# A change to a kernel

A Trainium2 kernel in Tile. Each change is traced through the code before it is run; then its result is given, and at the end why.

## The inputs

From the reference program:

~~~python
D_MODEL = 1024
BATCH = 1
SEQ = 512
DEPTH = 2
PLE_DIM = 256
HEAD_DIM = 64
DA_HEADS = 4
DA_V = 2 * HEAD_DIM
DA_QK = DA_HEADS * 2 * HEAD_DIM
DA_WIDTH = DA_HEADS * DA_V
MLA_HEADS = 8
MLA_NOPE = 64
MLA_ROPE = 32
MLA_V = 64
MLA_Q_RANK = 256
MLA_KV_RANK = 128
MLA_WIDTH = MLA_HEADS * MLA_V
SW_HEADS = 8
SW_KV_HEADS = 2
SW_GROUP = SW_HEADS // SW_KV_HEADS
SW_WINDOW = 128
SW_WIDTH = SW_HEADS * HEAD_DIM
N_BRANCHES = 3
REL_BUCKETS = 32
REL_MAX_DIST = 128
BIAS_HEADS = DA_HEADS + SW_HEADS
Q_BLOCK = 128
ROPE_THETA = 10000.0
EPS = 1e-6
NEG = -1e30
IN_SIZES = (DA_QK, DA_QK, DA_WIDTH, DA_WIDTH,
            MLA_Q_RANK, MLA_KV_RANK, MLA_ROPE, MLA_WIDTH,
            SW_HEADS * HEAD_DIM, SW_KV_HEADS * HEAD_DIM, SW_KV_HEADS * HEAD_DIM, SW_WIDTH,
            N_BRANCHES * D_MODEL)
IN_TOTAL = sum(IN_SIZES)
N_A_LAYERS = DEPTH // 2
N_B_LAYERS = DEPTH - N_A_LAYERS
RMS_EPS = 1e-6
RET_HEADS = D_MODEL // 256
RET_QK_DIM = D_MODEL // RET_HEADS
RET_CHUNK = 128
def setup_inputs(seed=0):
    out = dict(first_inputs(seed))
    for name, value in second_inputs(seed + 1).items():
        if name != "x":
            out[name + "_2"] = value
    return out
def setup_inputs(seed=0):
    import zlib
    import numpy as np
    out = dict(_drawn_inputs(seed))
    spreads = {}
    factors = {'mla_q_norm': 3.226,
     'sw_sinks': 3.552,
     'ret_gn_gain_2': 4.827,
     'kv_norm_2': 5.278,
     'norm_mix_post_2': 4.051,
     'norm_ffn_pre_2': 3.164,
     'norm_ffn_post_2': 4.727,
     'ffn_conv_b_2': 4.657}
    for name, (base, spread) in spreads.items():
        noise = np.random.default_rng([zlib.crc32(name.encode()), seed]).standard_normal(out[name].shape)
        drawn = base * np.exp(spread * noise) if base else spread * noise
        out[name] = __import__('jax').numpy.asarray(drawn.astype(out[name].dtype))
    for name, factor in factors.items():
        out[name] = (out[name] * factor).astype(out[name].dtype)
    return out
~~~

## The kernel

This version passes the check below. Parts that the changes do not touch are left out, as marked.

~~~python
import math
import heapq
import itertools
from contextlib import ExitStack
import numpy as np
import concourse.bass as bass
import concourse.tile as tile
from concourse import mybir
F32 = mybir.dt.float32
F32R = mybir.dt.float32r
I32 = mybir.dt.int32
AF = mybir.ActivationFunctionType
ALU = mybir.AluOpType
AX = mybir.AxisListType
S = 512
D = 1024
BIG = 1e30
EPS = 1e-6
DFF = 2816
SWAP16 = [(i + 16) % 32 for i in range(32)]
LAT = dict(
    ba=4000, ca=1300, fa=9000, pa=4000, bb=3800, cb=1500, fb=3000, pb=3000, bc=3000, cc=1300, fc=3000, pc=2500,
# ... lines 23 to 25 left out
PAIRS = np.concatenate([np.arange(64 * h, 64 * h + 64) for j in range(4) for h in (j, j + 4)])
# ... lines 27 to 53 left out
        for nm in ("w_br_a", "w_br_b", "w_br_c", "w_out", "w_ple_gate", "w_ple_proj"):
# ... lines 55 to 77 left out
ROWS = {
# ... lines 79 to 82 left out
KU = 4
def weight_plan():
    plan, off = {}, 0
    for key, parts in weight_slabs():
        nkt = ROWS[parts[0][0][0]] // 128
        cols = sum(len(c) for _, c in parts)
        units = []
        for k0 in range(0, nkt, KU):
            nk = min(KU, nkt - k0)
            units.append((off, k0, nk, cols))
            off += 128 * nk * cols
        plan[key] = units
    return plan, off
# ... lines 96 to 100 left out
        for (nm, l), cols in parts:
# ... lines 102 to 111 left out
def t5_bucket(n):
    n = np.maximum(n, 0)
    nf = np.maximum(n, 1).astype(np.float32)
    large = 16 + (np.log(nf / np.float32(16)) / np.float32(math.log(8.0)) * np.float32(16)).astype(np.int32)
    return np.where(n < 16, n, np.minimum(large, 31))
# ... lines 117 to 152 left out
SMALL = [
# ... lines 154 to 158 left out
    for nm in SMALL:
# ... lines 160 to 170 left out
    for nm, a in constants().items():
        arrays["c_" + nm] = np.ascontiguousarray(a)
    return arrays
class Units:
    def __init__(self, net, key, pool=None):
        self.net, self.key, self.pool = net, key, pool
        self.plan = net.plan[key]
        self.nkt = self.plan[-1][1] + self.plan[-1][2]
        self.cols = self.plan[0][3]
        self.scale = net.gain_cols(key, self.cols)
        self.t = {}
    def __getitem__(self, k):
        if k not in self.t:
# ... lines 184 to 188 left out
            raw = net.raw_p.tile([128, 1024], F32, tag="raw", name="raw")[:, 0:n * cols]
# ... lines 190 to 192 left out
            for i in range(n):
                hi = (self.pool or net.w_p).tile([128, 512], F32R, tag="whi", name="whi", bufs=8)[:, 0:cols]
                lo = (self.pool or net.w_p).tile([128, 512], F32R, tag="wlo", name="wlo", bufs=8)[:, 0:cols]
# ... lines 196 to 208 left out
class Net:
    def __init__(self, nc, tc, A, ctx):
        self.nc, self.tc, self.A, self.ctx = nc, tc, A, ctx
        self.plan, _ = weight_plan()
        pool = lambda name, bufs, **kw: ctx.enter_context(tc.tile_pool(name=name, bufs=bufs, **kw))
        self.per = pool("per", 1)
        self.raw_p = pool("raw", 2)
        self.w_p = pool("w", 8)
        self.ps = pool("ps", 1, space=bass.MemoryType.PSUM)
        self.dram = pool("dram", 1, space=bass.MemoryType.DRAM)
        self.sm = pool("sm", 3)
        self.hT = self.per.tile([128, 8, S], F32R, name="hThi")
        self.lT = self.per.tile([128, 8, S], F32R, name="hTlo")
        self.ident = self.per.tile([128, 128], F32, name="ident")
        nc.sync.dma_start(out=self.ident, in_=A["c_ident"])
        self.mhalf = self.per.tile([128, 4], F32, name="mhalf")
        nc.gpsimd.memset(self.mhalf, -0.5)
        self.gains = self.per.tile([128, 11, 8], F32, name="gains")
# ... lines 227 to 231 left out
    def gain_cols(self, key, cols):
        if key.startswith("dkq"):
            return [(0, 256, 6), (256, 512, 3)]
        for pre, g in (("dv", 6), ("up0", 4), ("up1", 5), ("rqk", 2), ("rv", 2), ("rg", 2)):
            if key.startswith(pre):
                return [(0, cols, g)]
        if key[:2] in ("qb", "kv"):
            return [(0, cols, (7 if key[0] == "q" else 9) + int(key[-1]))]
        if key[:-1] in ("av", "az", "aq", "ak", "b", "bz", "cq", "ckv", "cz") or key[0] == "g":
            return [(0, cols, int(key[1]) if key[0] == "g" else int(key[-1]))]
    def adv(self, ns):
        self.clock += ns
    def later(self, ns, fn, ev=None):
        self.seq += 1
        heapq.heappush(self.heap, (self.clock + ns, self.seq, fn, ev))
    def pop(self):
        due, _, fn, ev = heapq.heappop(self.heap)
        self.clock = max(self.clock, due)
        fn()
        if ev is not None:
            self.events.add(ev)
    def tick(self):
        while self.heap and self.heap[0][0] <= self.clock:
            self.pop()
    def need(self, *evs):
        for ev in evs:
            while ev not in self.events:
                self.pop()
    def drain(self):
        while self.heap:
            self.pop()
    def run(self, *gens):
        for g in gens:
            for _ in g:
                self.tick()
# ... lines 267 to 270 left out
        def done():
            fly[0] -= 1
# ... lines 273 to 284 left out
    def pool(self, name, bufs=1):
        return self.tc.tile_pool(name=name, bufs=bufs, reuse_waits="tile")
    def mm(self):
        return self.ps.tile([128, 512], F32, tag="mm", name="mm", bufs=4)
    def sc(self):
        return self.ps.tile([128, 512], F32, tag="sc", name="sc", bufs=3)
    def ob(self):
        return self.ps.tile([128, 512], F32, tag="ob", name="ob", bufs=1)
    def first(self):
        return self.per.tile([128, 4, 512], F32, tag="first", name="first", bufs=1)
    def small(self, n, tag, bufs=None):
        return self.sm.tile([128, n], F32, tag=tag, name=tag, bufs=bufs)
    def mm3(self, out, a, b, start, stop):
        mm = self.nc.tensor.matmul
        mm(out, a[0], b[0], start=start, stop=False)
        mm(out, a[0], b[1], start=False, stop=False)
        mm(out, a[1], b[0], start=False, stop=stop)
        self.adv(3 * (max(107.0, out.shape[1] / 2.4) + 2.5))
    def mm4(self, out, a, b, start=True, stop=True):
        self.nc.tensor.matmul(out, a, b, start=start, stop=stop)
        self.adv(max(216.0, 4 * out.shape[1] / 2.4))
    def tr(self, out, in_):
        self.nc.tensor.transpose(out, in_, self.ident)
        self.adv(110)
    def proj_n(self, key, x, evac, c0=0, c1=None, units=None, mode="pair", ready=None):
        u = units or Units(self, key)
        c1 = u.cols if c1 is None else c1
        groups = ((0, 1), (2, 3)) if mode == "pair" else ((0,), (1,), (2,), (3,))
        for grp in groups:
            if ready:
                self.need(*[ready + (b,) for b in grp])
            pss = [self.mm()[:, 0:c1 - c0] for _ in grp]
            for k in range(u.nkt):
                hi, lo = u[k]
                for b, ps in zip(grp, pss):
                    self.mm3(ps, x(k, b), (hi[:, c0:c1], lo[:, c0:c1]), k == 0, k == u.nkt - 1)
                    if k == u.nkt - 1:
                        evac(b, ps)
                yield
    def proj_n_long(self, key, x, evac, tail=6, ready=None, other=False):
# ... lines 325 to 333 left out
        for b in range(4):
# ... lines 335 to 337 left out
            evac(b, pss[b])
    def proj_t(self, key, x, evac, m0=0, m1=None, units=None, ready=None, halves=1):
        u = units or Units(self, key)
        m1 = u.cols if m1 is None else m1
        ms = list(range(m0, m1, 128))
        if halves == 2:
            groups = [(ms, 0, 256), (ms, 256, 512)]
        else:
            groups = [(ms[i:i + 2], 0, S) for i in range(0, len(ms), 2)]
        pss = {}
        for grp, ta, tb in groups:
            if ready:
                self.need(*[ready + (b,) for b in range(ta // 128, tb // 128)])
            for m in grp:
                if m not in pss:
                    pss[m] = self.mm()
            for k in range(u.nkt):
                hi, lo = u[k]
                for m in grp:
                    mc = min(128, m1 - m)
                    self.mm3(pss[m][0:mc, ta:tb], (hi[:, m:m + mc], lo[:, m:m + mc]), x(k, ta, tb),
                             k == 0, k == u.nkt - 1)
                    if k == u.nkt - 1 and tb == S:
                        evac((m - m0) // 128, pss[m][0:mc, :])
                yield
    @staticmethod
    def xn(pair):
        h, l = pair
        return lambda k, b: (h[:, k, 128 * b:128 * b + 128], l[:, k, 128 * b:128 * b + 128])
    @staticmethod
    def xt(pair):
        h, l = pair
        return lambda k, a, b: (h[:, k, a:b], l[:, k, a:b])
    def rstd(self, ssq, n, count, more=None):
        nc = self.nc
        a, y = self.small(n, f"rs_a{n}"), self.small(n, f"rs_y{n}")
        if more is None:
            nc.gpsimd.tensor_scalar(a, ssq, 1.0 / count, EPS, op0=ALU.mult, op1=ALU.add)
        else:
            nc.gpsimd.tensor_scalar(a, ssq, more, 1.0 / count, op0=ALU.add, op1=ALU.mult)
        nc.gpsimd.tensor_tensor(out=y, in0=a, in1=self.mhalf[:, 0:n], op=ALU.pow)
        return y
# ... lines 380 to 392 left out
    def to_hT(self, src, b, scale=None):
        for j in range(2):
            self.split_t(src[:, 512 * j:512 * j + 512], self.hT[:, 4 * j:4 * j + 4, 128 * b:128 * b + 128],
                         self.lT[:, 4 * j:4 * j + 4, 128 * b:128 * b + 128], scale=scale)
    def sumsq(self, src, junk, tag, bufs=None):
        s = self.small(1, tag, bufs)
        self.nc.scalar.activation(junk, src, AF.Square, accum_out=s)
        return s
    def norm_h(self, pool, x, hbufs=2):
        h = pool.tile([128, D], F32, tag="h", name="h", bufs=hbufs)
        r = self.rstd(self.sumsq(x, h, "ssq"), 1, D)
        self.nc.scalar.activation(h, x, AF.Copy, scale=r)
        return h
    def new_x(self, name):
        return [self.dram.tile([128, D], F32, name=f"{name}_{b}") for b in range(4)]
    def sq(self, ps, tag, bufs=None):
        junk = self.per.tile([128, 512], mybir.dt.bfloat16, tag="junk", name="junk", bufs=1)
        return self.sumsq(ps, junk, tag, bufs)
    def tail0(self, gain):
        m0 = self.first()
        gpost = self.per.tile([128, D], F32, tag="gpost", name="gpost", bufs=1)
        self.nc.sync.dma_start(out=gpost, in_=gain.partition_broadcast(128))
        ss = {}
        def ev(b, ps):
            ss[b] = self.sq(ps, "ss0", bufs=8)
            self.nc.vector.tensor_tensor(out=m0[:, b, :], in0=ps, in1=gpost[:, 0:512], op=ALU.mult)
            self.nc.gpsimd.tensor_scalar(ss[b], ss[b], D * EPS, None, op0=ALU.add)
        return (m0, ss, gpost), ev
    def tail1(self, P, half, gen, xs, xo, nxt, keep=None):
        nc = self.nc
        m0, ss, gpost = half
        def ev(b, ps):
            s1 = self.sq(ps, "ss1")
            xb = P.tile([128, D], F32, tag="xb", name="xb", bufs=2) if keep is None else keep[b]
            nc.gpsimd.dma_start(out=xb, in_=xs[b])
            r = self.rstd(s1, 1, D, ss[b])
            t = P.tile([128, 512], F32, tag="t", name="t", bufs=2)
            nc.vector.tensor_tensor(out=t, in0=ps, in1=gpost[:, 512:], op=ALU.mult)
            for src, c0 in ((m0[:, b, :], 0), (t, 512)):
                xv = xb[:, c0:c0 + 512]
                nc.vector.scalar_tensor_tensor(out=xv, in0=src, scalar=r, in1=xv, op0=ALU.mult, op1=ALU.add)
                if xo is not None:
                    nc.gpsimd.dma_start(out=xo[b][:, c0:c0 + 512], in_=xv)
            nxt(b, xb)
        self.run(gen(ev))
    def norm_next(self, P, ev, delay, hbufs=2):
        def f(b, x):
            h = self.norm_h(P, x, hbufs)
            self.later(delay, lambda: self.to_hT(h, b), ev=(ev, b))
        return f
    def first_n(self, key, ev, pool=None, units=None):
        t = self.first()
        self.run(self.proj_n(key, self.xn((self.hT, self.lT)), lambda b, ps: self.nc.scalar.copy(t[:, b, :], ps),
                             units=units or Units(self, key, pool), mode="tok", ready=(ev,)))
        return t
    def softmax_rows(self, ps, t, bias, nm, den, init=3 * BIG):
        nc = self.nc
        nc.vector.tensor_tensor_reduce(out=t, in0=ps, in1=bias, scale=1.0, scalar=init,
                                       op0=ALU.add, op1=ALU.min, accum_out=nm)
        nc.scalar.activation(t, t, AF.Exp, bias=nm, scale=-1.0, accum_out=den)
    def w4(self, P):
        return P.tile([128, 512], F32, tag="w4", name="w4", bufs=4)
    def st(self, P, bufs=4):
        return P.tile([128, 512], F32, tag="s", name="s", bufs=bufs)
    def copy(self, out, in_):
        self.flip ^= 1
        if self.flip:
            self.nc.scalar.copy(out, in_)
        else:
            self.nc.vector.tensor_copy(out, in_)
    def transposed(self, P, blocks):
        tp = self.sc()
        for j, t in enumerate(blocks):
            self.tr(tp[:, 128 * j:128 * j + 128], t)
        pt = self.w4(P)
        self.copy(pt[:, 0:128 * len(blocks)], tp[:, 0:128 * len(blocks)])
        return pt
    def pv_pair(self, o, n, pt, v):
        for kb in range(n):
            for s in range(2):
                self.nc.tensor.matmul(o[64 * s:64 * s + 64, :], v(s, kb), pt(s, kb), start=kb == 0, stop=kb == n - 1)
            self.adv(269)
    def finish_t(self, P, o, r, z, gh, gl, ev, delay):
        nc = self.nc
        m = r.shape[1]
        n = 128 * m
        wb, u = self.w4(P)[:, 0:n], self.w4(P)[:, 0:n]
        nc.scalar.activation(wb.rearrange("p (m s e) -> p m s e", m=m, s=2),
                             r.unsqueeze(3).to_broadcast([128, m, 2, 64]), AF.Copy)
        uv = u.rearrange("p (m t) -> p m t", m=m)
        nc.vector.tensor_tensor(out=uv, in0=o, in1=z, op=ALU.mult)
        def f():
            rb = self.sc()[:, 0:n]
            for j in range(m):
                self.tr(rb[:, 128 * j:128 * j + 128], wb[:, 128 * j:128 * j + 128])
            nc.vector.tensor_tensor(out=u, in0=rb, in1=u, op=ALU.mult)
            nc.scalar.activation(gh, uv, AF.Copy)
            nc.gpsimd.tensor_tensor(out=gl, in0=uv, in1=gh.bitcast(F32), op=ALU.subtract)
        self.later(delay, f, ev=ev)
    def biases(self, p):
        nc, A = self.nc, self.A
        tab = p.tile([32, 12], F32, name="tab")
        nc.sync.dma_start(out=tab, in_=A["rel_bias"])
        self.nb = []
        for nm, h0, n, w, c0 in (("da", 0, 4, 512, 0), ("sw", 4, 8, 128, 128)):
            oh = p.tile([32, w], F32, name=f"oh{nm}")
            nc.sync.dma_start(out=oh, in_=A[f"c_oh_{nm}"])
            len_ = 640 if nm == "da" else 384
            v = p.tile([128, n, len_], F32, name=f"v{nm}")
            nc.gpsimd.memset(v, BIG)
            per = 512 // w
            for j in range(0, n, per):
                ps = self.mm()
                for i in range(per):
                    self.mm4(ps[:, w * i:w * i + w], tab[:, h0 + j + i:h0 + j + i + 1].to_broadcast([32, 128]), oh)
                nc.vector.tensor_scalar(v[:, j:j + per, c0:c0 + w], ps.rearrange("p (h c) -> p h c", h=per), -1.0, None,
                                        op0=ALU.mult)
            row = len_ + 1
            d = self.dram.tile([n, 128 * row], F32, name=f"nb{nm}")
            ap = d[:, :]
            nc.gpsimd.dma_start(out=bass.AP(ap.tensor, ap.offset, [[row, 128], [128 * row, n], [1, len_]]), in_=v)
            self.nb.append(bass.AP(ap.tensor, ap.offset + 127, [[len_, 128], [128 * row, n], [1, len_ - 128]]))
    def setup_rope(self, pool):
        nc, A = self.nc, self.A
        cs = pool.tile([128, S], F32, name="ropec")
        sn = pool.tile([128, S], F32, name="ropes")
        with self.pool("rsetup") as p:
            pi = p.tile([128, S], I32, name="pi")
            nc.sync.dma_start(out=pi, in_=A["positions"].rearrange("o s -> (o s)").partition_broadcast(128))
            iv = p.tile([128, 1], F32, name="iv")
            sg = p.tile([128, 1], F32, name="sg")
            nc.sync.dma_start(out=iv, in_=A["c_invf"])
            nc.sync.dma_start(out=sg, in_=A["c_sgn"])
            ang = p.tile([128, S], F32, name="ang")
            nc.vector.tensor_copy(ang, pi)
            nc.vector.tensor_scalar(ang, ang, iv, None, op0=ALU.mult)
            k = p.tile([128, S], F32, name="k")
            r = p.tile([128, S], F32, name="r")
            RND = 12582912.0
            nc.vector.tensor_scalar(k, ang, 1.0 / (2 * math.pi), RND, op0=ALU.mult, op1=ALU.add)
            nc.vector.tensor_scalar(k, k, RND, None, op0=ALU.subtract)
            rest, cur = 2 * math.pi, ang
            for bits in (5, 13, 21, None):
                part = rest if bits is None else math.floor(rest * 2 ** bits) / 2 ** bits
                rest -= part
                nc.vector.scalar_tensor_tensor(out=r, in0=k, scalar=-part, in1=cur, op0=ALU.mult, op1=ALU.add)
                cur = r
            lim = 3.1415925
            t = p.tile([128, S], F32, name="t")
            nc.vector.tensor_scalar(t, r, lim, -lim, op0=ALU.min, op1=ALU.max)
            nc.scalar.activation(sn, t, AF.Sin)
            nc.vector.tensor_scalar(sn, sn, sg, None, op0=ALU.mult)
            t2 = p.tile([128, S], F32, name="t2")
            nc.vector.tensor_scalar(t2, r, math.pi / 2, -2 * math.pi, op0=ALU.is_gt, op1=ALU.mult)
            nc.vector.scalar_tensor_tensor(out=t2, in0=r, scalar=math.pi / 2, in1=t2, op0=ALU.add, op1=ALU.add)
            nc.vector.tensor_scalar(t2, t2, lim, -lim, op0=ALU.min, op1=ALU.max)
            nc.scalar.activation(cs, t2, AF.Sin)
        return cs, sn
    def lam(self, P, l):
        nc = self.nc
        lam_init = 0.8 - 0.6 * math.exp(-0.3 * l)
        lamt = P.tile([128, 256], F32, name="lamt")
        nc.sync.dma_start(out=lamt, in_=self.A["da_lambda"][l].rearrange("a d -> (a d)").partition_broadcast(128))
        lp = P.tile([128, 2, 64], F32, name="lp")
# ... lines 557 to 564 left out
        return nlam
    def silu2(self, ps, out, P):
        th = self.w4(P)
        self.nc.scalar.activation(th, ps, AF.Tanh, scale=0.5)
        self.nc.vector.scalar_tensor_tensor(out=out, in0=th, scalar=1.0, in1=ps, op0=ALU.add, op1=ALU.mult)
    def gate(self, l, j, s, P):
        sig = P.tile([128, 4, 512], F32, tag="sig", name="sig", bufs=2)
        g = self.proj_n(f"g{l}_{2 * j + s}", self.xn((self.hT, self.lT)),
                        lambda b, ps: self.nc.scalar.activation(sig[:, b, :], ps, AF.Tanh, scale=0.5))
        return sig, g
    def branch(self, l, j, s, sig, pair, y, mode="pair", ready=None):
        nc = self.nc
        def ev(b, ps):
            yv = y[:, b, 512 * s:512 * s + 512]
            if j == 0:
                nc.vector.scalar_tensor_tensor(out=yv, in0=sig[:, b, :], scalar=1.0, in1=ps, op0=ALU.add, op1=ALU.mult)
            else:
                nc.vector.scalar_tensor_tensor(out=sig[:, b, :], in0=sig[:, b, :], scalar=1.0, in1=ps,
                                               op0=ALU.add, op1=ALU.mult)
                nc.gpsimd.tensor_tensor(out=yv, in0=yv, in1=sig[:, b, :], op=ALU.add)
            if j == 2 and s == 1:
                self.later(LAT["y"], lambda: self.to_hT(y[:, b, :], b, scale=0.25), ev=(f"y{l}", b))
        return self.proj_n(f"w_br_{'abc'[j]}{l}_{s}", self.xn(pair), ev, mode=mode, ready=ready)
    def finish_a(self, g, r, z, pair, i, ev):
        nc = self.nc
        gv = g.rearrange("p (h e) -> p h e", h=4)
        nc.vector.tensor_tensor(out=gv, in0=gv, in1=r.unsqueeze(2).to_broadcast([128, 4, 128]), op=ALU.mult)
        nc.gpsimd.tensor_tensor(out=g, in0=g, in1=z, op=ALU.mult)
        gh, gl = pair
        self.later(LAT["fa"], lambda: self.split_t(g, gh[:, :, 128 * i:128 * i + 128], gl[:, :, 128 * i:128 * i + 128]),
                   ev=ev)
    def start(self, xs):
        nc = self.nc
        with self.pool("n0") as P:
            self.biases(P)
            u = Units(self, "av0")
            x, h = [], []
            for b in range(4):
                x.append(P.tile([128, D], F32, name=f"x{b}"))
                nc.sync.dma_start(out=x[b], in_=xs[b])
                if b < 2:
                    u[4 * b], u[4 * b + 2]
            for b in range(4):
                h.append(self.norm_h(P, x[b], 4))
                self.later(3000 * b, lambda b=b: self.to_hT(h[b], b), ev=("h0", b))
            return self.first_n("av0", "h0", units=u)
    def block1(self, l, rope, v):
        nc, A = self.nc, self.A
        h = (self.hT, self.lT)
        hn, ht = self.xn(h), self.xt(h)
        lam_init = 0.8 - 0.6 * math.exp(-0.3 * l)
        with self.pool(f"lam{l}") as P:
            nlam = self.lam(P, l)
        stack = ExitStack()
        P = stack.enter_context(self.pool(f"att{l}"))
        qk = lambda shape: P.tile(shape, F32, tag="qk", name="qk", bufs=4)
        vt = self.first
        zt = lambda: P.tile([128, 4, 512], F32, tag="z", name="z", bufs=1)
        gt = lambda: tuple(P.tile([128, 4, 512], F32R, tag=t, name=t, bufs=1) for t in ("gh", "gl"))
        def bias_t(src, n, heads=1):
            t = P.tile([128, 2048], F32, tag="bias", name="bias", bufs=1)[:, 0:n]
            t = t.rearrange("p (h c) -> p h c", h=heads) if heads > 1 else t
            nc.sync.dma_start(out=t, in_=src)
            return t
        gsub = P.tile([128, 128], F32, name="gsub")
        nc.sync.dma_start(out=gsub, in_=A["da_subln"][l].partition_broadcast(128))
        nc.vector.tensor_scalar(gsub, gsub, 1.0 - lam_init, None, op0=ALU.mult)
        sink = self.small(8, "sink", 2)
        nc.sync.dma_start(out=sink, in_=A["sw_sinks"][l].partition_broadcast(128))
        nsink = self.small(8, "nsink", 2)
        nc.vector.tensor_scalar(nsink, sink, -1.0, None, op0=ALU.mult)
        q, k = qk([128, 4, 512]), qk([128, 4, 512])
        self.run(self.proj_t(f"aq{l}", ht, lambda m, ps: nc.scalar.mul(q[:, m, :], ps, -0.125)))
        self.run(self.proj_t(f"ak{l}", ht, lambda m, ps: nc.scalar.copy(k[:, m, :], ps)))
        z = zt()
        def ev_az(b, ps):
            self.silu2(ps, z[:, b, :], P)
            zv = z[:, b, :].rearrange("p (h e) -> p h e", h=4)
            nc.gpsimd.tensor_tensor(out=zv, in0=zv, in1=gsub.unsqueeze(1).to_broadcast([128, 4, 128]), op=ALU.mult)
        self.run(self.proj_n(f"az{l}", hn, ev_az))
        nb = bias_t(self.nb[0], 2048, 4)
# ... lines 646 to 650 left out
                items.append(self.item_a(P, q, k, v, z, nb, nlam, ga, i, hd, hold, f"ga{l}"))
        lat = P.tile([128, 6, 512], F32R, tag="y", name="lat", bufs=1)
        bh, bl = lat[:, 0:3], lat[:, 3:6]
        krt = P.tile([128, 512], F32, name="krt")
        cs, sn = rope
        def ev_b(b, ps):
            g = self.w4(P)
            ss = self.small(2, "ss2")
            nc.scalar.activation(g[:, 0:256], ps[:, 0:256], AF.Square, accum_out=ss[:, 0:1])
            nc.scalar.activation(g[:, 256:384], ps[:, 256:384], AF.Square, accum_out=ss[:, 1:2])
            nc.vector.tensor_scalar(ss[:, 1:2], ss[:, 1:2], 2.0, None, op0=ALU.mult)
            r = self.rstd(ss, 2, 256)
            nc.scalar.activation(g[:, 0:256], ps[:, 0:256], AF.Copy, scale=r[:, 0:1])
            nc.scalar.activation(g[:, 256:384], ps[:, 256:384], AF.Copy, scale=r[:, 1:2])
            nc.vector.tensor_copy(g[:, 384:416], ps[:, 384:416])
            def tr():
                tp = self.sc()
                tok = slice(128 * b, 128 * b + 128)
                for j in range(3):
                    self.tr(tp[:, 128 * j:128 * j + 128], g[:, 128 * j:128 * j + 128])
                self.tr(tp[0:32, 384:512], g[:, 384:416])
                tv = tp[:, 0:384].rearrange("p (j t) -> p j t", j=3)
                nc.scalar.activation(bh[:, :, tok], tv, AF.Copy)
                nc.vector.tensor_tensor(out=bl[:, :, tok], in0=tv, in1=bh[:, :, tok].bitcast(F32), op=ALU.subtract)
                t1, t2 = [self.w4(P)[0:32, 0:128] for _ in range(2)]
                nc.vector.tensor_tensor(out=t1, in0=tp[0:32, 384:512], in1=cs[0:32, tok], op=ALU.mult)
                nc.vector.stream_shuffle(t2, tp[0:32, 384:512], SWAP16)
                nc.gpsimd.tensor_tensor(out=t2, in0=t2, in1=sn[0:32, tok], op=ALU.mult)
                nc.gpsimd.tensor_tensor(out=krt[64:96, tok], in0=t1, in1=t2, op=ALU.add)
            self.later(LAT["lat"], tr, ev=(f"lat{l}", b))
        def fill_a():
            yield from self.proj_n(f"b{l}", hn, ev_b)
            for s in range(2):
                sig, g = self.gate(l, 0, s, P)
                sigs.append(sig)
                yield from g
# ... lines 687 to 690 left out
        v = vt()
        kv = (bh[:, 2:3], bl[:, 2:3])
        self.run(self.proj_n(f"kvv{l}", self.xn(kv), lambda b, ps: self.copy(v[:, b, :], ps)))
        qh, kh = [qk([128, 4, 512]), qk([128, 4, 512])], [qk([128, 4, 512]), qk([128, 4, 512])]
        bt, kvt = self.xt((bh, bl)), self.xt(kv)
        def ev_nope(dst, eng):
            def f(m, ps):
                for s in range(2):
                    d = dst[m // 2][0:64, 2 * (m % 2) + s, :]
                    if eng:
                        nc.vector.tensor_copy(d, ps[64 * s:64 * s + 64, :])
                    else:
                        nc.scalar.copy(d, ps[64 * s:64 * s + 64, :])
            return f
        def ev_rope(m, ps):
            t, sh = self.w4(P), self.w4(P)
            nc.vector.stream_shuffle(sh, ps, SWAP16)
            nc.vector.tensor_tensor(out=t, in0=ps, in1=cs, op=ALU.mult)
            nc.gpsimd.tensor_tensor(out=sh, in0=sh, in1=sn, op=ALU.mult)
            for hd in range(4):
                pr = slice(32 * hd, 32 * hd + 32)
                nc.vector.tensor_tensor(out=qh[m][64:96, hd, :], in0=t[pr], in1=sh[pr], op=ALU.add)
        self.run(self.proj_t(f"qbn{l}", bt, ev_nope(qh, 0)))
        self.run(self.proj_t(f"qbr{l}", bt, ev_rope))
        self.run(self.proj_t(f"kvk{l}", kvt, ev_nope(kh, 1)))
        for hf in range(2):
            nc.gpsimd.tensor_copy(kh[hf][64:96, :, :], krt[64:96].unsqueeze(1).to_broadcast([32, 4, 512]))
        z = zt()
        self.run(self.proj_t(f"bz{l}", ht, lambda m, ps: self.silu2(ps, z[:, m, :], P)))
        y = P.tile([128, 4, D], F32, tag="y", name="y", bufs=1)
        self.need(*[(f"ga{l}", i) for i in range(4)])
        causal = bias_t(A["c_causal"], 512)
        self.run(self.branch(l, 0, 0, sigs[0], ga, y), self.branch(l, 0, 1, sigs[1], ga, y))
        gb = gt()
        items = []
        for hf in range(2):
            for i in range(4):
                hold = {}
                for hp in range(2):
                    items.append(self.item_b(P, qh[hf], kh[hf], v, z, causal, gb, hf, i, hp, hold, f"gb{l}"))
        sigs = []
        def fill_b():
            for s in range(2):
                sig, g = self.gate(l, 1, s, P)
                sigs.append(sig)
                yield from g
        rest = self.mix(items, fill_b(), pace=LAT["pb"])
        self.run(rest)
        v = vt()
        q, k = qk([128, 4, 512]), qk([128, 512])
        self.run(self.proj_t(f"cq{l}", ht, lambda m, ps: nc.scalar.mul(q[:, m, :], ps, -0.125)))
        def ev_ckv(b, ps):
            t = self.w4(P)
            nc.vector.tensor_copy(t[:, 0:128], ps[:, 0:128])
            nc.scalar.copy(v[:, b, 0:128], ps[:, 128:256])
            def f():
                tp = self.sc()[:, 0:128]
                self.tr(tp, t[:, 0:128])
                nc.vector.tensor_copy(k[:, 128 * b:128 * b + 128], tp)
            self.later(LAT["ck"], f, ev=(f"ck{l}", b))
# ... lines 751 to 764 left out
        def fill_c():
            for s in range(2):
                sig, g = self.gate(l, 2, s, P)
                sigs.append(sig)
                yield from g
# ... lines 770 to 773 left out
        self.run(self.branch(l, 2, 1, sigs[1], gc, y, mode="tok"))
# ... lines 775 to 778 left out
    def item_a(self, P, q, k, v, z, nb, nlam, pair, i, hd, hold, ev):
        nc = self.nc
        n = i + 1
        w = 128 * n
        def A(done):
            nm, den = self.small(2, "nm"), self.small(2, "den")
            e = []
            for m in range(2):
                ps = self.sc()[:, 0:w]
                pr = slice(64 * m, 64 * m + 64)
                self.mm4(ps, q[pr, hd, 128 * i:128 * i + 128], k[pr, hd, 0:w])
                t = self.st(P)[:, 0:w]
                self.softmax_rows(ps, t, nb[:, hd, 512 - w:], nm[:, m:m + 1], den[:, m:m + 1])
                e.append(t)
            r = self.small(2, "rden")
            nc.vector.reciprocal(r, den)
            nc.vector.tensor_tensor(out=r[:, 1:2], in0=r[:, 1:2], in1=nlam, op=ALU.mult)
            nc.vector.tensor_scalar(e[1], e[1], r[:, 1:2], None, op0=ALU.mult)
            nc.vector.scalar_tensor_tensor(out=e[0], in0=e[0], scalar=r[:, 0:1], in1=e[1], op0=ALU.mult, op1=ALU.add)
            def B():
                pt = self.transposed(P, [e[0][:, 128 * j:128 * j + 128] for j in range(n)])
                def C():
                    if hd == 0:
                        hold["o"] = self.ob()
                    o = hold["o"]
                    for kb in range(n):
                        self.mm4(o[:, 128 * hd:128 * hd + 128], pt[:, 128 * kb:128 * kb + 128],
                                 v[:, kb, 128 * hd:128 * hd + 128], kb == 0, kb == n - 1)
                    if hd == 3:
                        oc, sq = self.w4(P), self.w4(P)
                        nc.scalar.copy(oc, o)
                        nc.scalar.activation(sq, oc, AF.Square)
                        ss = self.small(4, "ss4")
                        nc.vector.tensor_reduce(out=ss, in_=sq.rearrange("p (h e) -> p h e", h=4), axis=AX.X, op=ALU.add)
                        self.finish_a(g=oc, r=self.rstd(ss, 4, 128), z=z[:, i, :], pair=pair, i=i, ev=(ev, i))
                    done()
                self.later(LAT["ca"], C)
            self.later(LAT["ba"] + 400 * i, B)
        return A
    def item_b(self, P, q, k, v, z, causal, pair, hf, i, hp, hold, ev):
        nc = self.nc
        n = i + 1
# ... lines 821 to 895 left out
    def block1_tail(self, l, half, xs, xo, nev, nxt_first):
        nc, A = self.nc, self.A
        hn = self.xn((self.hT, self.lT))
        with self.pool(f"tail{l}") as P:
            ph = P.tile([128, 2, 512], F32R, name="ph")
            pl = P.tile([128, 2, 512], F32R, name="pl")
            for b in range(4):
                pt = P.tile([128, 256], F32, tag="pt", name="pt", bufs=4)
# ... lines 904 to 906 left out
            x1 = [P.tile([128, D], F32, name=f"x1_{b}") for b in range(4)]
            def nxt(b, x):
                self.later(LAT["x1"], lambda: self.to_hT(x, b), ev=(f"x1{l}", b))
            self.tail1(P, half, lambda ev: self.proj_n(f"w_out{l}_1", hn, ev, mode="tok"), xs, None, nxt, keep=x1)
            self.need(*[(f"p{l}", b) for b in range(4)])
            pn = self.xn((ph, pl))
            pp = [P.tile([128, 4, 512], F32, name=f"pp{s}") for s in range(2)]
            for s in range(2):
                self.run(self.proj_n(f"w_ple_proj{l}_{s}", pn, lambda b, ps: nc.scalar.mul(pp[s][:, b, :], ps, 0.5)))
            def ev(s):
                def f(b, ps):
                    th = P.tile([128, 512], F32, tag="th", name="th", bufs=2)
                    nc.scalar.activation(th, ps, AF.Tanh, scale=0.5)
                    nc.vector.scalar_tensor_tensor(out=th, in0=th, scalar=1.0, in1=pp[s][:, b, :],
                                                   op0=ALU.add, op1=ALU.mult)
                    xv = x1[b][:, 512 * s:512 * s + 512]
                    nc.vector.tensor_tensor(out=xv, in0=xv, in1=th, op=ALU.add)
                    if s == 1:
                        nc.gpsimd.dma_start(out=xo[b], in_=x1[b])
                        if nev is not None:
                            self.norm_next(P, nev, LAT["nl"])(b, x1[b])
                return f
            self.run(self.proj_n(f"w_ple_gate{l}_0", hn, ev(0), ready=(f"x1{l}",)))
            self.run(self.proj_n(f"w_ple_gate{l}_1", hn, ev(1), mode="tok"))
            if nxt_first is not None:
                return self.first_n(nxt_first, nev, pool=P)
    def retention(self, v0, xs, xo):
        nc, A = self.nc, self.A
        h = (self.hT, self.lT)
        hn, ht = self.xn(h), self.xt(h)
        outer = ExitStack()
        Y = outer.enter_context(self.pool("retY"))
        yh = Y.tile([128, 16, 512], F32R, name="yh")
        yl = Y.tile([128, 16, 512], F32R, name="yl")
        with self.pool("ret") as P:
            rc = P.tile([128, 512], F32, name="rc")
            rs = P.tile([128, 512], F32, name="rs")
            nc.sync.dma_start(out=rc, in_=A["c_rcos"])
            nc.sync.dma_start(out=rs, in_=A["c_rsin"])
            vs, qks = {0: v0}, {}
            def g_qk(hd):
                t = qks[hd] = P.tile([128, 4, 512], F32, tag="rqk", name="rqk", bufs=2)
                pair = {}
                def ev(m, ps):
                    pair[m] = ps
                    if m % 2:
                        a, b = pair[m - 1], ps
                        w = [self.w4(P) for _ in range(2)]
                        nc.vector.tensor_tensor(out=t[:, m - 1, :], in0=a, in1=rc, op=ALU.mult)
                        nc.vector.tensor_tensor(out=w[0], in0=b, in1=rs, op=ALU.mult)
                        nc.vector.tensor_tensor(out=t[:, m, :], in0=b, in1=rc, op=ALU.mult)
                        nc.vector.tensor_tensor(out=w[1], in0=a, in1=rs, op=ALU.mult)
                        nc.gpsimd.tensor_tensor(out=t[:, m - 1, :], in0=t[:, m - 1, :], in1=w[0], op=ALU.subtract)
                        nc.gpsimd.tensor_tensor(out=t[:, m, :], in0=t[:, m, :], in1=w[1], op=ALU.add)
                return self.proj_t(f"rqk{hd}", ht, ev)
            def g_v(hd):
                t = P.tile([128, 4, 512], F32, tag="rv", name="rv", bufs=1) if hd % 2 else self.first()
                vs[hd] = t
                return self.proj_n(f"rv{hd}", hn, lambda b, ps: nc.scalar.copy(t[:, b, :], ps))
            xy = self.xn((yh, yl))
            self.run(g_qk(0))
            for hd in range(4):
                sg = P.tile([128, 4, 512], F32, tag="sgg", name="sgg", bufs=1)
                gng = P.tile([128, 512], F32, tag="gng", name="gng", bufs=1)
                nc.sync.dma_start(out=gng, in_=A["ret_gn_gain_2"][0, 512 * hd:512 * hd + 512].partition_broadcast(128))
                dec = P.tile([128, 512], F32, tag="dec", name="dec", bufs=2)
                nc.sync.dma_start(out=dec, in_=A["c_decay"][:, hd, :])
                def ev_g(b, ps):
                    nc.scalar.activation(sg[:, b, :], ps, AF.Silu)
                    nc.gpsimd.tensor_tensor(out=sg[:, b, :], in0=sg[:, b, :], in1=gng, op=ALU.mult)
                self.run(self.proj_n(f"rg{hd}", hn, ev_g))
                pt = P.tile([128, 1280], F32, tag="rpt", name="rpt", bufs=1)
                items = [self.item_r(P, qks[hd], vs[hd], sg, dec, pt, (yh, yl), hd, i) for i in range(4)]
                def fill(hd=hd):
                    yield from g_v(hd + 1)
                    yield from g_qk(hd + 1)
# ... lines 983 to 993 left out
        return f
    def item_r(self, P, qk, v, sg, dec, pt, pair, hd, i):
        nc = self.nc
        off = (0, 512, 896, 1152)
# ... lines 998 to 1023 left out
    def first_t(self, key, ev, pool=None):
        t = self.first()
        self.run(self.proj_t(key, self.xt((self.hT, self.lT)), lambda m, ps: self.copy(t[:, m, :], ps),
                             units=Units(self, key, pool), ready=(ev,), halves=2))
        return t
    def ffn(self, l, first, xs, xo, nxt_first):
        nc, A = self.nc, self.A
        outer = ExitStack()
        Q = outer.enter_context(self.pool(f"act{l}"))
        ah = Q.tile([128, 22, 512], F32R, name="ah")
        al = Q.tile([128, 22, 512], F32R, name="al")
        ht = self.xt((self.hT, self.lT))
        with self.pool(f"up{l}") as P:
            cw = P.tile([128, 4, 22], F32, name="cw")
            nc.sync.dma_start(out=cw, in_=A["conv"][l])
            def act(g, v, j):
                c = P.tile([128, 512], F32, tag="c", name="c", bufs=3)
                nc.scalar.activation(c, g, AF.Identity, scale=cw[:, 2, j:j + 1], bias=cw[:, 3, j:j + 1])
                for d in (1, 2):
                    nc.vector.scalar_tensor_tensor(out=c[:, d:], in0=g[:, 0:512 - d], scalar=cw[:, 2 - d, j:j + 1],
                                                   in1=c[:, d:], op0=ALU.mult, op1=ALU.add)
                nc.scalar.activation(c, c, AF.Gelu_apprx_tanh)
                a = P.tile([128, 512], F32, tag="a", name="a", bufs=3)
                nc.vector.tensor_tensor(out=a, in0=c, in1=v, op=ALU.mult)
                nc.scalar.activation(ah[:, j, :], a, AF.Copy)
                nc.gpsimd.tensor_tensor(out=al[:, j, :], in0=a, in1=ah[:, j, :].bitcast(F32), op=ALU.subtract)
# ... lines 1050 to 1053 left out
                def ev(m, ps):
                    g[m] = ps
                    if m % 2:
                        act(g[m - 1], ps, 2 * s + m // 2)
# ... lines 1058 to 1070 left out
    def rotary(self, P, src, m, kT, qT, perm):
        nc = self.nc
        cos, sin = self.dtab
        sh, t = self.w4(P), self.w4(P)
        nc.vector.stream_shuffle(sh, src, [i + 8 if i < 8 else i - 8 if i < 16 else i for i in range(32)])
        nc.vector.tensor_tensor(out=t, in0=src, in1=cos, op=ALU.mult)
        nc.gpsimd.tensor_tensor(out=sh, in0=sh, in1=sin, op=ALU.mult)
        dst = (kT if m < 2 else qT)[:, m % 2, :]
        if perm:
            dst, sh, t = (dst.rearrange("p (c l) -> p c l", c=4), sh.rearrange("p (l c) -> p c l", c=4),
                          t.rearrange("p (l c) -> p c l", c=4))
        nc.gpsimd.tensor_tensor(out=dst, in0=sh, in1=t, op=ALU.add)
    def dilated(self, kq0, xs, xo):
        nc, A = self.nc, self.A
        outer = ExitStack()
        O = outer.enter_context(self.pool("dilO"))
        oh = O.tile([128, 8, 512], F32R, name="oh")
        ol = O.tile([128, 8, 512], F32R, name="ol")
        with self.pool("dil") as P:
            band = P.tile([128, 256], F32, name="band")
            nc.sync.dma_start(out=band, in_=A["c_band"])
            cau2 = P.tile([128, 128], F32, name="cau2")
# ... lines 1093 to 1095 left out
            for nm in ("c_dcos", "c_dsin"):
                t = P.tile([128, 512], F32, name=nm)
# ... lines 1098 to 1101 left out
            def per(k, b):
                return tuple(x[:, k, :].rearrange("p (l c) -> p c l", c=4)[:, b, :] for x in h)
            order = [(0, g) for g in (0, 1, 2)] + [(qt, g) for qt in (1, 2, 3) for g in (1, 2, 0)]
            sets, stats = {}, {}
            def new_set(qt, g):
                t = [P.tile([128, 2, 512], F32, tag=tag, name=tag, bufs=2) for tag in ("kT", "qT", "dv")]
                sets[qt, g] = t[0], t[1], t[2].rearrange("p a (b e) -> p (a b) e", e=256)
                return sets[qt, g]
            def g_v(qt, g, v):
                return self.proj_n(f"dv{qt}_{g}", nat if g == 0 else per, lambda b, ps: self.copy(v[:, b, :], ps))
            def g_set(qt, g):
                kT, qT, v = new_set(qt, g)
                yield from self.proj_t(f"dkq{qt}_{g}", ht, lambda m, ps: self.rotary(P, ps, m, kT, qT, g > 0))
                yield from g_v(qt, g, v)
# ... lines 1116 to 1122 left out
            for n, (qt, g) in enumerate(order):
                if g < 2:
                    stats[qt, g] = P.tile([128, 4, 8 if g == 0 else 16], F32, tag=f"st{g}", name=f"st{g}", bufs=2)
                st = stats[qt, min(g, 1)]
                st = st[:, :, 8:16] if g == 2 else st[:, :, 0:8]
                o = P.tile([128, 2, 512], F32, tag=f"OT{g}", name=f"OT{g}", bufs=2)
# ... lines 1129 to 1201 left out
    def natural(self, P, s, qt):
        d = self.dram.tile([512, 16], F32, name=f"dm{qt}")
        self.nc.gpsimd.dma_start(out=d.rearrange("(l c) e -> l c e", c=4), in_=s)
        r = P.tile([128, 4, 16], F32, tag="sN", name="sN", bufs=2)
        self.nc.gpsimd.dma_start(out=r, in_=d.rearrange("(b p) e -> p b e", p=128))
        return r
    def merge(self, P, qt, outs, s0, s12, pair):
        nc = self.nc
        small = lambda tag: P.tile([128, 4, 4], F32, tag=tag, name=tag, bufs=2)
        nm = small("mg_nm")
# ... lines 1212 to 1215 left out
        ws = P.tile([128, 3, 4, 4], F32, tag="mg_w", name="mg_w", bufs=2)
# ... lines 1217 to 1226 left out
        oh, ol = pair
        def spread(m, g):
            w = P.tile([128, 512], F32, tag="wb", name="wb", bufs=3)
            nc.scalar.activation(w.rearrange("p (i s e) -> p i s e", i=4, s=2),
                                 ws[:, g, :, 2 * m:2 * m + 2].unsqueeze(3).to_broadcast([128, 4, 2, 64]), AF.Copy)
            self.later(LAT["sd"], lambda: part(m, g, w), ev=("do", qt, m) if g == 2 else None)
        def part(m, g, w):
            rb = self.sc()
            for i in range(4):
                self.tr(rb[:, 128 * i:128 * i + 128], w[:, 128 * i:128 * i + 128])
            a = outs[g][:, m, :]
            tt(out=a, in0=rb, in1=a, op=ALU.mult)
            if g:
                nc.gpsimd.tensor_tensor(out=outs[0][:, m, :], in0=outs[0][:, m, :], in1=a, op=ALU.add)
            if g == 2:
                a = outs[0][:, m, :]
                nc.scalar.activation(oh[:, 2 * qt + m, :], a, AF.Copy)
                tt(out=ol[:, 2 * qt + m, :], in0=a, in1=oh[:, 2 * qt + m, :].bitcast(F32), op=ALU.subtract)
# ... lines 1245 to 1247 left out
def input_blocks(A):
    x = A["x"]
    return [x[0, 128 * b:128 * b + 128, :] for b in range(4)]
def build(nc, tc, A, out_blocks, parts=None):
# ... lines 1252 to 1286 left out
def kernel(**inputs):
# ... lines 1288 to 1292 left out
    for name, a in arrays.items():
        aps[name] = nc.dram_tensor(f"in_{name}", a.shape, mybir.dt.from_np(a.dtype), kind="ExternalInput").ap()
    out = nc.dram_tensor("out_0", (1, S, D), F32, kind="ExternalOutput").ap()
# ... lines 1296 to 1300 left out
~~~

## The check

Each version is built for the chip and then run in the instruction-level simulator with its race detector on. The run must end, and the outputs must be finite and agree with the reference within bounds. A version can fail by a data race, a semaphore race, a deadlock, NaN or inf, wrong values, a read of memory that it has not written, or a refusal by the build. The simulator fills memory that was never written with NaN and refuses most reads of bytes that still belong to an earlier tile. Tile gives a tile its slot at its first write; tiles of one tag take their slots in the order in which the code first writes them, while other ready work may be reordered; a deadlock over slots is found when the kernel is built.

## Change 1, to the kernel above

~~~diff
--- before.py
+++ after.py
@@ -424,7 +424,7 @@
         def ev(b, ps):
             s1 = self.sq(ps, "ss1")
             xb = P.tile([128, D], F32, tag="xb", name="xb", bufs=2) if keep is None else keep[b]
-            nc.gpsimd.dma_start(out=xb, in_=xs[b])
+            nc.sync.dma_start(out=xb, in_=xs[b])
             r = self.rstd(s1, 1, D, ss[b])
             t = P.tile([128, 512], F32, tag="t", name="t", bufs=2)
             nc.vector.tensor_tensor(out=t, in0=ps, in1=gpost[:, 512:], op=ALU.mult)
@@ -432,7 +432,7 @@
                 xv = xb[:, c0:c0 + 512]
                 nc.vector.scalar_tensor_tensor(out=xv, in0=src, scalar=r, in1=xv, op0=ALU.mult, op1=ALU.add)
                 if xo is not None:
-                    nc.gpsimd.dma_start(out=xo[b][:, c0:c0 + 512], in_=xv)
+                    nc.sync.dma_start(out=xo[b][:, c0:c0 + 512], in_=xv)
             nxt(b, xb)
         self.run(gen(ev))
     def norm_next(self, P, ev, delay, hbufs=2):
@@ -489,20 +489,22 @@
             nc.scalar.activation(gh, uv, AF.Copy)
             nc.gpsimd.tensor_tensor(out=gl, in0=uv, in1=gh.bitcast(F32), op=ALU.subtract)
         self.later(delay, f, ev=ev)
-    def biases(self, p):
+    def bias_inputs(self, p):
         nc, A = self.nc, self.A
-        tab = p.tile([32, 12], F32, name="tab")
-        nc.sync.dma_start(out=tab, in_=A["rel_bias"])
+        t = [p.tile([32, n], F32, name=f"bi{n}") for n in (12, 512, 128)]
+        for a, nm in zip(t, ("rel_bias", "c_oh_da", "c_oh_sw")):
+            nc.sync.dma_start(out=a, in_=A[nm])
+        return t
+    def biases(self, p, tab, ohd, ohs):
+        nc = self.nc
         self.nb = []
-        for nm, h0, n, w, c0 in (("da", 0, 4, 512, 0), ("sw", 4, 8, 128, 128)):
-            oh = p.tile([32, w], F32, name=f"oh{nm}")
-            nc.sync.dma_start(out=oh, in_=A[f"c_oh_{nm}"])
+        for nm, h0, n, w, c0, oh in (("da", 0, 4, 512, 0, ohd), ("sw", 4, 8, 128, 128, ohs)):
             len_ = 640 if nm == "da" else 384
             v = p.tile([128, n, len_], F32, name=f"v{nm}")
             nc.gpsimd.memset(v, BIG)
             per = 512 // w
             for j in range(0, n, per):
-                ps = self.mm()
+                ps = self.mm() if h0 else self.sc() if j < 3 else self.ob()
                 for i in range(per):
                     self.mm4(ps[:, w * i:w * i + w], tab[:, h0 + j + i:h0 + j + i + 1].to_broadcast([32, 128]), oh)
                 nc.vector.tensor_scalar(v[:, j:j + per, c0:c0 + w], ps.rearrange("p (h c) -> p h c", h=per), -1.0, None,
@@ -510,7 +512,7 @@
             row = len_ + 1
             d = self.dram.tile([n, 128 * row], F32, name=f"nb{nm}")
             ap = d[:, :]
-            nc.gpsimd.dma_start(out=bass.AP(ap.tensor, ap.offset, [[row, 128], [128 * row, n], [1, len_]]), in_=v)
+            nc.sync.dma_start(out=bass.AP(ap.tensor, ap.offset, [[row, 128], [128 * row, n], [1, len_]]), in_=v)
             self.nb.append(bass.AP(ap.tensor, ap.offset + 127, [[len_, 128], [128 * row, n], [1, len_ - 128]]))
     def setup_rope(self, pool):
         nc, A = self.nc, self.A
@@ -596,16 +598,18 @@
     def start(self, xs):
         nc = self.nc
         with self.pool("n0") as P:
-            self.biases(P)
+            tab = self.bias_inputs(P)
             u = Units(self, "av0")
             x, h = [], []
             for b in range(4):
                 x.append(P.tile([128, D], F32, name=f"x{b}"))
                 nc.sync.dma_start(out=x[b], in_=xs[b])
-                if b < 2:
-                    u[4 * b], u[4 * b + 2]
+                u[2 * b]
+                if b:
+                    h.append(self.norm_h(P, x[b - 1], 4))
+            h.append(self.norm_h(P, x[3], 4))
+            self.biases(P, *tab)
             for b in range(4):
-                h.append(self.norm_h(P, x[b], 4))
                 self.later(3000 * b, lambda b=b: self.to_hT(h[b], b), ev=("h0", b))
             return self.first_n("av0", "h0", units=u)
     def block1(self, l, rope, v):
@@ -651,7 +655,7 @@
                 items.append(self.item_a(P, q, k, v, z, nb, nlam, ga, i, hd, hold, f"ga{l}"))
         lat = P.tile([128, 6, 512], F32R, tag="y", name="lat", bufs=1)
         bh, bl = lat[:, 0:3], lat[:, 3:6]
-        krt = P.tile([128, 512], F32, name="krt")
+        kh = [qk([128, 4, 512]), qk([128, 4, 512])]
         cs, sn = rope
         def ev_b(b, ps):
             g = self.w4(P)
@@ -676,7 +680,7 @@
                 nc.vector.tensor_tensor(out=t1, in0=tp[0:32, 384:512], in1=cs[0:32, tok], op=ALU.mult)
                 nc.vector.stream_shuffle(t2, tp[0:32, 384:512], SWAP16)
                 nc.gpsimd.tensor_tensor(out=t2, in0=t2, in1=sn[0:32, tok], op=ALU.mult)
-                nc.gpsimd.tensor_tensor(out=krt[64:96, tok], in0=t1, in1=t2, op=ALU.add)
+                nc.gpsimd.tensor_tensor(out=kh[0][64:96, 0, tok], in0=t1, in1=t2, op=ALU.add)
             self.later(LAT["lat"], tr, ev=(f"lat{l}", b))
         def fill_a():
             yield from self.proj_n(f"b{l}", hn, ev_b)
@@ -691,7 +695,7 @@
         v = vt()
         kv = (bh[:, 2:3], bl[:, 2:3])
         self.run(self.proj_n(f"kvv{l}", self.xn(kv), lambda b, ps: self.copy(v[:, b, :], ps)))
-        qh, kh = [qk([128, 4, 512]), qk([128, 4, 512])], [qk([128, 4, 512]), qk([128, 4, 512])]
+        qh = [qk([128, 4, 512]), qk([128, 4, 512])]
         bt, kvt = self.xt((bh, bl)), self.xt(kv)
         def ev_nope(dst, eng):
             def f(m, ps):
@@ -711,12 +715,15 @@
                 pr = slice(32 * hd, 32 * hd + 32)
                 nc.vector.tensor_tensor(out=qh[m][64:96, hd, :], in0=t[pr], in1=sh[pr], op=ALU.add)
         self.run(self.proj_t(f"qbn{l}", bt, ev_nope(qh, 0)))
+        z = zt()
+        gz = self.proj_t(f"bz{l}", ht, lambda m, ps: self.silu2(ps, z[:, m, :], P))
+        self.run(itertools.islice(gz, 8))
         self.run(self.proj_t(f"qbr{l}", bt, ev_rope))
+        self.run(gz)
         self.run(self.proj_t(f"kvk{l}", kvt, ev_nope(kh, 1)))
-        for hf in range(2):
-            nc.gpsimd.tensor_copy(kh[hf][64:96, :, :], krt[64:96].unsqueeze(1).to_broadcast([32, 4, 512]))
-        z = zt()
-        self.run(self.proj_t(f"bz{l}", ht, lambda m, ps: self.silu2(ps, z[:, m, :], P)))
+        kr = kh[0][64:96, 0:1, :]
+        nc.gpsimd.tensor_copy(kh[1][64:96], kr.to_broadcast([32, 4, 512]))
+        nc.gpsimd.tensor_copy(kh[0][64:96, 1:4, :], kr.to_broadcast([32, 3, 512]))
         y = P.tile([128, 4, D], F32, tag="y", name="y", bufs=1)
         self.need(*[(f"ga{l}", i) for i in range(4)])
         causal = bias_t(A["c_causal"], 512)
@@ -805,7 +812,7 @@
                         self.mm4(o[:, 128 * hd:128 * hd + 128], pt[:, 128 * kb:128 * kb + 128],
                                  v[:, kb, 128 * hd:128 * hd + 128], kb == 0, kb == n - 1)
                     if hd == 3:
-                        oc, sq = self.w4(P), self.w4(P)
+                        oc, sq = P.tile([128, 512], F32, tag="oc", name="oc", bufs=1), self.w4(P)
                         nc.scalar.copy(oc, o)
                         nc.scalar.activation(sq, oc, AF.Square)
                         ss = self.small(4, "ss4")
@@ -922,7 +929,7 @@
                     xv = x1[b][:, 512 * s:512 * s + 512]
                     nc.vector.tensor_tensor(out=xv, in0=xv, in1=th, op=ALU.add)
                     if s == 1:
-                        nc.gpsimd.dma_start(out=xo[b], in_=x1[b])
+                        nc.sync.dma_start(out=xo[b], in_=x1[b])
                         if nev is not None:
                             self.norm_next(P, nev, LAT["nl"])(b, x1[b])
                 return f
~~~

### Trace

1. The hunks, in diff order.
- `tail1`: the load of `xb` and the stores to `xo[b]` move from the gpsimd queue to sync.
- `biases` is split. `bias_inputs` loads tiles `bi12`, `bi512` and `bi128`. The "da" products use PSUM tags `sc` (j 0..2) and `ob` (j 3), "sw" keeps `mm`, and the store of `v` moves to sync.
- `start`: `u[2*b]` and the norms are interleaved with the x loads, and the biases come after them.
- `block1`: `krt` is removed. `kh` is allocated before `qh` (tag `qk`, bufs=4), and the rotated key goes to `kh[0][64:96, 0, tok]`.
- `block1`: `z = zt()` and `gz` (the bz projection) move up. Eight steps of `gz` run, then `qbr`, then the rest of `gz`, then `kvk`. The rope copies now read `kh[0]`.
- `item_a`: `oc` gets its own tag `oc`, bufs=1.
- `block1_tail`: the `xo` store moves to sync.

2. Queue moves. Do the fp32 copies stay legal on sync? Every source and destination is F32, with no cast, accumulate or PSUM operand. The Trainium skill's DMA page ties cast and accumulate to gpsimd, and these plain copies do neither. Tile generates the waits from accesses, so the DRAM round trip of `nb` still has its dependency. Closed.

3. Biases. The `zip` pairs 12 with `rel_bias`, 512 with `c_oh_da`, and 128 with `c_oh_sw`, and the call unpacks them as `tab, ohd, ohs`. "da": w=512, per=1, j=0,1,2 take three `sc` slots and j=3 takes the one `ob` slot. "sw": w=128, per=4, j=0,4 take two of four `mm` slots. Each is one bank and is evacuated by the vector op right after its products. The DRAM pattern is unchanged: the largest in-row index read is 127+511=638, below the 640 written. Closed.

4. `start`. For cols=512, one `raw` tile of 1024 columns carries two k tiles, so `u[0], u[2], u[4], u[6]` cover k=0..7, as did the old calls. Norms: b=1,2,3 give h of x0,x1,x2, then x3 follows. The `h` tag has bufs=4 for four tiles. All four exist before the `later` calls index them. Closed.

5. `kh` before `qh`. First writes in tag `qk` now run q, k, `kh[0]` (in `tr`), `qh[0]`, `qh[1]` (qbn), `kh[1]` (kvk). The first four fill the slots. `qh[1]` and `kh[1]` take the slots of q and k after attention A's last score matmuls, and those matmuls precede them in the code. No cycle arises.

6. Rope bytes. `kr = kh[0][64:96, 0:1, :]` is written by the four `tr` calls, under events `lat{l}`. `ev_nope` writes only partitions 0:64. The copy into `[64:96, 1:4]` is disjoint from its source at index 0, and the copy to `kh[1]` covers all four. Shapes 32x4x512 and 32x3x512 match, and the start partition is 64 on both sides. Closed by those slices.

7. `oc` with one slot. Its last reader is `split_t`, queued 9000 ns after the C of head 3. Could the next `oc` be written in the code before it? At `pa=4000`, four heads make 16000 ns, longer than 9000. The pacing lines of `mix` are left out, as is the item loop, so this rests on the nominal pace. No failure is shown.

8. `z` moved up. Old z is read in attention A's `finish_a`. The new z is first written after `kvv`, which already overwrites the single `first` slot that A's C steps read as v. So z's new place adds no crossing that v did not already have.

9. `gz` interleaved. `bz{l}` has 512 columns and 1024 rows: nkt=8, `ms=[0,128,256,384]`, groups [0,128] and [256,384]. Each group yields eight times. `islice(gz, 8)` stops at the eighth yield, after k=7 and both evacuations of group one. No `mm` tile is left half accumulated. But what does the suspended generator still hold?

10. It holds `u`. `__getitem__` makes a tile only under `if k not in self.t`, so group two reads the same `hi, lo` as group one. Part of `__getitem__` is left out, but this test shows the reuse. The tiles are `tag="whi", bufs=8` and `tag="wlo", bufs=8` in `net.w_p`. Group one created k=0..7, which is eight tiles in eight slots. Each has a reader still to come: the group-two matmul of that k. So none of the eight can be released yet.

11. Next, `self.run(self.proj_t(f"qbr{l}", bt, ev_rope))` runs. `Units(self, key)` is given no pool, so it uses the same `net.w_p` and the same tags. The q rank 256 gives nkt=2, hence two new `whi` and two new `wlo`. The first write of `whi` for qbr k=0 is a ninth tile and needs a slot of bz. The earliest such release follows a group-two matmul of `gz`, written in the code only at `self.run(gz)`.

12. Can the scheduler pull that matmul ahead? Group two, k=0, writes fresh `mm` tiles for m=256 and 384. qbr's own `mm` tiles for m=0 and 128 are taken and written earlier in the code, and tiles of one tag are first written in code order. So the group-two `mm` tiles cannot be first written before the qbr `mm` tiles. The qbr `mm` tiles are first written by `mm3` with `hi` of qbr k=0, which waits for the slot.

13. The cycle: qbr `whi` waits for the release of a bz `whi`. That release waits for the group-two matmul, which waits for the qbr `mm` tiles to be first written. Those wait for qbr `whi`. Four `mm` banks do not help, since the order of first writes binds. Formerly bz ran all sixteen steps in one go, so all eight weight tiles had seen their last reader before the next key.

14. Remaining places: `self.run(gz)` before `kvk` would be sound on its own, since `kvk` follows the end of bz. `y` is first written after kvk, the last reader of `lat` in the shared tag `y`.

15. Forecast: the interleaved bz projection pins all eight `whi`/`wlo` slots while qbr needs two more, and the `mm` order forbids the release. This does not depend on timing and is met when the kernel is built. The `oc` slot is only a possible second fault. A deadlock over slots is expected.

Verdict before the run: it deadlocks (chance of passing: 7 in 100).

### Result

The version deadlocked.

~~~text
DeadlockException: Deadlock detected!
Tile gpost_10090 (needed by I-10091, InstDMACopy from kernel.py::414) is waiting for a slot of tag 'gpost' (without tag= or offset=, a tile's tag is its name) of pool 'per' (bufs=1); all of that tag's slots are held by gpost_4690.
Tile bias_3659 (needed by I-3660, InstDMACopy from kernel.py::631) is waiting for a slot of tag 'bias' (without tag= or offset=, a tile's tag is its name) of pool 'att0' (bufs=1); all of that tag's slots are held by bias_2193.
Tile whi_2066 (needed by I-2068, InstActivation from kernel.py::204) is waiting for a slot of tag 'whi' (without tag= or offset=, a tile's tag is its name) of pool 'w' (bufs=8); all of that tag's slots are held by whi_1970, whi_1974, whi_1992, whi_1996, whi_2014, whi_2018, whi_2036, whi_2040.
Tile raw_2197 (needed by I-2198, InstDMACopy from kernel.py::192) is waiting for a slot of tag 'raw' (without tag= or offset=, a tile's tag is its name) of pool 'raw' (bufs=2); all of that tag's slots are held by raw_2064, raw_2162.
If the tiles on a line above must be live at the same time, raise bufs= for their tag or give some of them another tag.
  line 1303, in kernel: with tile.TileContext(nc) as tc:
~~~

## Trying a fix

Steps 10 to 13 found this fault: `whi_2066` is qbr's first weight tile, and the eight holders `whi_1970` to `whi_2040` are those of the suspended `gz`. The repair must finish `gz` before qbr requests weights; extra slots would cost unprinted space.

~~~diff
--- before.py
+++ after.py
@@ -718,7 +718,6 @@
         z = zt()
         gz = self.proj_t(f"bz{l}", ht, lambda m, ps: self.silu2(ps, z[:, m, :], P))
-        self.run(itertools.islice(gz, 8))
+        self.run(gz)
         self.run(self.proj_t(f"qbr{l}", bt, ev_rope))
-        self.run(gz)
         self.run(self.proj_t(f"kvk{l}", kvt, ev_nope(kh, 1)))
         kr = kh[0][64:96, 0:1, :]
~~~

Both groups of bz now read all eight weight pairs before qbr writes its first one, so every held slot has a printed last reader. The early `z`, the shared `kh` and the queue moves stay, and no space is added. All of `z` is now written before qbr, but the A-phase reads of old `z` still precede it. The single `oc` slot and its left-out pacing remain the main risk; the message shows no wait on it. Chance of passing: 84 in 100.

The patched version passed the check.

The pass confirms that an unbroken bz lets the build order every weight slot; the patched version was not run on a chip. It cures the fault and gives up only the overlap of qbr with bz's second group. "The repair must finish `gz` before qbr requests weights" is too strong: running qbr to its end before bz starts also frees the slots. That `whi_2066` is qbr's, and that old `z` is read in time, rest partly on left-out lines. No other printed line suspends a projection this way.

## Why change 1 failed

The check's description gives the rule that decides the case: a tile gets its slot at its first write, and tiles of one tag are first written in code order. The message shows the rest: when all slots of a tag are held, the next tile waits until a holder is released. The printed test `if k not in self.t` keeps a bz weight alive for its second column group. Before the change, one `self.run` took bz through both groups, so each weight had its last reader in the code before the next key asked for a slot.

On a chip. The build stops while the instructions are being ordered, so no program exists and nothing reaches a chip.

The trace in hindsight. Steps 9 to 13 decided it, and they hold. The message confirms the eight holders and the blocked `whi`; the `mm` link is an inference from the order of first writes. Step 7 rested on the left-out `mix`. The patched version keeps `oc` with bufs=1 and passes, so for the simulator that doubt is closed. It also keeps the `kh[0]` rope path, the queue moves and the reordered `start`, which pass together but were not tested one by one. Step 4 assumed how many k tiles a raw load holds, a left-out line.

To carry over. When a projection generator is suspended between column groups and another projection runs meanwhile, count the cached weight tiles that still await readers against the tag's bufs. Then check whether the suspended group's PSUM tiles come after the new projection's in first-write order.
